# A change to a kernel

A Trainium2 kernel in raw Bass. Each change is traced through the code before it is run; then its result is given, and at the end why.

## The inputs

From the reference program:

~~~python
D_MODEL = 2048
BATCH = 1
SEQ = 256
DEPTH = 1
MEM_LEN = 256
DA_HEADS = 4
DA_HEAD_DIM = 128
DA_V_DIM = 2 * DA_HEAD_DIM
RET_HEADS = 4
RET_QK_DIM = 128
RET_V_DIM = 256
MIX_WIDTH = DA_HEADS * DA_V_DIM + RET_HEADS * RET_V_DIM
COL_SIZES = (
    DA_HEADS * 2 * DA_HEAD_DIM,
    DA_HEADS * 2 * DA_HEAD_DIM,
    DA_HEADS * DA_V_DIM,
    RET_HEADS * RET_QK_DIM,
    RET_HEADS * RET_QK_DIM,
    RET_HEADS * RET_V_DIM,
    RET_HEADS * RET_V_DIM,
)
IN_COLS = sum(COL_SIZES)
XATTN_HEADS = 4
XATTN_HEAD_DIM = D_MODEL // XATTN_HEADS
D_FF = ((8 * D_MODEL + 3 * 256 - 1) // (3 * 256)) * 256
BLOCK = 128
CHUNK = 128
NORM_EPS = 1e-6
NEG_INF = -1e30
HEAD_DIM = 128
N_Q_HEADS = 8
N_KV_HEADS = 2
GQA_GROUP = N_Q_HEADS // N_KV_HEADS
ATTN_WIDTH = N_Q_HEADS * HEAD_DIM
KV_WIDTH = N_KV_HEADS * HEAD_DIM
WINDOW = 128
SPAN = BLOCK + 2 * WINDOW
N_BUCKETS = 32
MAX_DISTANCE = 128
POOL_SIZES = (2, 4, 8, 16)
N_POOL_GROUPS = len(POOL_SIZES)
POOL_WIDTH = D_MODEL // 2
def setup_inputs(seed=0):
    out = dict(first_inputs(seed))
    for name, value in second_inputs(seed + 1).items():
        if name != "x":
            out[name + "_2"] = value
    return out
def setup_inputs(seed=0):
    import zlib
    import numpy as np
    out = dict(_drawn_inputs(seed))
    spreads = {}
    factors = {'lambda_q1': 6.964,
     'da_subln_g': 5.821,
     'norm_x_g': 8.0,
     'norm_mem_g': 8.0,
     'norm_ffn_g': 4.614,
     'norm_f_g': 2.869,
     'rel_bias_table_2': 8.0,
     'b_ada_2': 2.758,
     'pre_norm_g_2': 8.0,
     'post_norm_g_2': 41.553,
     'attn_sink_2': 8.0,
     'pool_scale_2': 24.238,
     'w_branch_attn_2': 3.903,
     'b_merge_2': 64.0}
    for name, (base, spread) in spreads.items():
        noise = np.random.default_rng([zlib.crc32(name.encode()), seed]).standard_normal(out[name].shape)
        drawn = base * np.exp(spread * noise) if base else spread * noise
        out[name] = __import__('jax').numpy.asarray(drawn.astype(out[name].dtype))
    for name, factor in factors.items():
        out[name] = (out[name] * factor).astype(out[name].dtype)
    return out
~~~

## The kernel

This version passes the check below. Parts that the changes do not touch are left out, as marked.

~~~python
import math
from collections import deque, namedtuple
from contextlib import ExitStack
import numpy as np
import concourse.bass as bass
from concourse import mybir
F32 = mybir.dt.float32
F32R = mybir.dt.float32r
ALU = mybir.AluOpType
ACT = mybir.ActivationFunctionType
AX_X = mybir.AxisListType.X
D = 2048
S = 256
P = 128
PW = 512
EPS = 1e-6
NEG = -1e30
RAWS = 8
HALVES = 4
# ... lines 20 to 24 left out
def shape_constants():
# ... lines 26 to 42 left out
    for g, w in enumerate((2, 4, 8, 16)):
        lo, hi = np.clip(s - w // 2, 0, S), np.clip(s + w // 2, 0, S)
# ... lines 45 to 64 left out
Entry = namedtuple("Entry", "item add minus nth")
Step = namedtuple("Step", "n p c hf tiles form start end made job taken snap aside")
PRODUCTS = {"M3": (0, 0, True, 1, 0), "M5": (0, 1, True, 1, 1), "M1": (1, 1, False, 0, 0),
            "M2": (1, 0, False, 1, 0), "M6": (1, 1, True, 0, 0), "M7": (1, 1, True, 0, 1), "M4": (1, 1, False, 1, 1)}
READ = ("M5", "M1", "M6", "M7")
# ... lines 70 to 77 left out
SIGNALS = (
    "raw0", "raw1", "raw2", "raw3", "raw4", "raw5", "raw6", "raw7", "hi", "lo", "lo_pool", "half", "t0_end", "ada",
# ... lines 80 to 87 left out
    "t_sum", "snap", "snap_v", "pre", "fin", "gated", "hh",
# ... lines 89 to 92 left out
class Bank:
    def __init__(self, ap, full, free):
        self.ap, self.full, self.free, self.fills = ap, full, free, {}
    def fill(self, what):
        assert what not in self.fills
# ... lines 98 to 101 left out
class Jobs:
    def __init__(self):
        self.queue = deque()
    def start(self, job):
        self.queue.append(job)
# ... lines 107 to 114 left out
def pause(n):
    for _ in range(n):
        yield
def panel_groups(a):
    def rows(version, n, first=0):
        return tuple((j * PW, (version, first + j)) for j in range(n))
    def pairs(table):
# ... lines 122 to 129 left out
    groups = ones(table[:2]) + pairs(table[2:])
    for kind, w, met in (("o", w_o, rows("mix", 4)), ("xk", a["w_xk"][0], mem), ("xv", a["w_xv"][0], mem),
                         ("xq", a["w_xq"][0], rows("hx", 4)), ("xo", a["w_xo"][0], rows("xo", 4))):
        groups += pairs([Panel(kind, j, w, j * PW, met, None) for j in range(4)])
    for first, n, down in ((0, 4, "d"), (4, 4, "d"), (8, 3, "e")):
        for i in range(first, first + n):
            groups.append((Panel("g", i, a["w_gate"][0], i * PW, rows("hf", 4), None),
                           Panel("u", i, a["w_up"][0], i * PW, rows("hf", 4), None)))
        h = tuple((i * PW, ("h", i)) for i in range(first, first + n))
        done = first if down == "d" else 0
        table = [Panel(down, done + j, a["w_down"][0], j * PW, h, "last" if (down, j) == ("e", 3) else None)
                 for j in range(4)]
        groups += pairs(table) if down == "d" else pairs(table[:2]) + ones(table[2:])
    groups.append((Panel("kv", 0, w2, 1024, mod, "first"),))
    groups += pairs([Panel(kind, i, w2, col, mod, None) for kind, i, col in (
        ("q", 0, 0), ("ga", 0, 1536), ("q", 1, 512), ("ga", 1, 2048), ("pu", 0, 2560), ("gp", 0, 3584),
        ("pu", 1, 3072), ("gp", 1, 4096))])
    groups += pairs([Panel("m", 2 * n + b, a["w_merge_2"][0], b * D + n * PW, mod, None)
                     for n in range(4) for b in range(2)])
    for n in range(4):
        groups.append((Panel("ba", n, a["w_branch_attn_2"][0], n * PW, rows("ya", 2), None),))
        groups.append((Panel("bp", n, a["w_branch_pool_2"][0], n * PW, rows("yp", 2), None),))
    table = [Panel("out", j, a["w_out_2"][0], j * PW, rows("mg", 4), "last" if j == 3 else None) for j in range(4)]
    return groups + pairs(table[:2]) + ones(table[2:])
# ... lines 154 to 157 left out
class Stream:
    def __init__(self, groups):
        self.panels = [p for g in groups for p in g]
        self.index = {(p.kind, p.i): i for i, p in enumerate(self.panels)}
# ... lines 162 to 170 stand in the diff
                sets = (1 - self._set,)
                self._single(p)
            else:
                sets = (1 - self._set, self._set)
                self._pair(p, p + 1)
            for i, b in enumerate(sets):
# ... lines 177 to 183 stand in the diff
            self.last_of_item[entry.item] = n
# ... lines 185 to 208 stand in the diff
        self.steps.append(Step(n, p, c, hf, tiles, form, start, end, made, job, taken, snap, aside))
        if taken:
            self._done = n + 1
        if end:
            self.end[p] = n + 1
    def _single(self, p):
        panel = self.panels[p]
        n = 2 * len(panel.rows)
# ... lines 217 to 225 stand in the diff
        order = ([(h, (0, 1)) for h in range(a)] + [(h, (t,)) for t in range(2) for h in range(a, b)]
                 + [(h, (0, 1)) for h in range(b, n)])
        for h, tiles in order:
            self._step(base + h, p, h // 2, h % 2, tiles, start=(h == 0), end=(h == n - 1), taken=(1 in tiles))
    def _pair(self, f, s):
        q = len(self.pairs)
        self.role[f], self.role[s] = (0, q), (1, q)
        chunks = len(self.panels[f].rows)
        b22, b12, b11, b21 = (self._item(*which) for which in ((f, 0, 1), (f, 0, 0), (s, 0, 0), (s, 0, 1)))
        todo = iter([(c, hf) for c in range(1, chunks) for hf in range(2)])
        at = {}
        def normal(p, c, hf, **more):
            n = self._entry(self._item(p, c, hf))
            self._step(n, p, c, hf, tiles=(0, 1), end=(c == chunks - 1 and hf == 1), **more)
        def product(form, place, add=None, minus=False, **more):
# ... lines 241 to 248 stand in the diff
            normal(f, *next(todo), snap=("s1", q))
            product("M6", b22, b12)
            product("M2", b21, start=True, snap=("v", q))
            normal(f, *next(todo))
            normal(f, *next(todo))
        else:
            product("M2", b21, start=True, snap=("s1", q))
            product("M6", b22, b12)
            normal(f, *next(todo), snap=("v", q))
        product("M7", b11, b22, minus=True)
        normal(f, *next(todo), snap=("s3", q))
# ... lines 260 to 273 stand in the diff
        for i, st in enumerate(self.steps):
            key = self.panels[st.p].rows[st.c][1]
            uses = [(key, place_of(*key))]
            if st.form and PRODUCTS[st.form][2]:
                uses = [(form_of(key), "forms_" + place_of(*key)[0] if key[0] != "mg" else "forms_b")]
            for what, at in uses:
                last[what] = st.n + 1
                self.last_step[what] = i
                if lies.get(at, what) != what:
# ... lines 283 to 288 stand in the diff
        return n + 1 - (len(self.pool_halves) if n >= self.pool_halves.stop else 0)
    def fills(self, p):
        return self.bset[p], self.nth[p]
def form_of(key):
    return f"h{key[1]}" if key[0] == "h" else key[0]
def build_program(nc, a, out):
    with ExitStack() as ctx:
# ... lines 296 to 298 left out
        raw = sb("raw", [P, RAWS, 1024])
        whi = sb("whi", [P, HALVES, 1024], F32R)
        wlo = sb("wlo", [P, HALVES, 1024], F32R)
        at = {"a": (sb("ah", [P, 16, S], F32R), sb("al", [P, 16, S], F32R)),
# ... lines 303 to 314 left out
        scratch = nc.dram_tensor("rel_bias_rows", [8, P, 512], F32, kind="Internal").ap()
# ... lines 316 to 318 left out
                ap = ap.rearrange("p (a b) -> p a b", a=dims[0])
            return ap
        ps = [ctx.enter_context(nc.psum_tensor(f"ps{i}", [P, 512], F32)) for i in range(8)]
        T = [Bank(ps[4 + b], s[f"t{b}_full"], s[f"t{b}_free"]) for b in range(2)]
# ... lines 323 to 328 stand in the diff
            return s[f"ev{stream.bset[p]}{t}"], stream.nth[p]
        def ev_before(p, t):
            return s[f"ev{stream.bset[p]}{t}"], stream.nth[p] - 1
        def side_of(p, t):
            which = 2 * role[p][0] + t
            return None if which == 3 else side[:, which, :]
        def side_op(p):
            return ALU.add if role[p][0] else ALU.subtract
        def by_bank(p):
            return (1, 0) if role.get(p, (0, 0))[0] else (0, 1)
        def nth_of(kinds, paired):
            some = [p for p in range(len(panels)) if panels[p].kind in kinds and (p in role or not paired)]
            return {p: i for i, p in enumerate(some)}
        scaled_nth, gate_nth, added_nth = nth_of(SCALED, True), nth_of(GATES, False), nth_of(ADDED, True)
        def side_taken(p, t):
            if panels[p].kind in ADDED:
                panel, q = role[p]
                own = sum(2 - role[o][0] for o in added_nth if o < p)
                return s["pre"], own + t + 1
            return ev(p, t)
        def gate_done(p, t):
            if side_of(p, t) is None:
                return ev(p, t)
            return s["gated"], sum(2 - role[o][0] for o in gate_nth if o < p) + t + 1
# ... lines 353 to 355 left out
        def z(n):
            zcol[0] += n
            assert zcol[0] <= ZCOLS
# ... lines 359 to 362 left out
        ss_x, ss_2, ss_3, ss_m, ssf, ssg, sso = (z(8) for _ in range(7))
        ss_d, ss_e = [z(2) for _ in range(4)], [z(2) for _ in range(4)]
        sums = {name: z(2) for name in ("x", "r2", "r3", "mem", "out0", "out1")}
# ... lines 366 to 370 left out
        d_nm, d_rs, d_rr, d_cf = ([z(4) for _ in range(4)] for _ in range(4))
        c_nm, c_nms, c_rs, c_rr = ([z(2) for _ in range(4)] for _ in range(4))
        w_nm, w_nm2, w_rs, w_es, w_tot, w_rr = ([z(2) for _ in range(8)] for _ in range(6))
# ... lines 374 to 377 left out
        PR, AA, AAT = region(22, 3, 2, 384), region(25, 1.5), region(26.5, 1.5)
# ... lines 379 to 386 left out
        GF, ACC = region(0, 8), [region(8, 8), region(32, 8)]
# ... lines 388 to 395 left out
        SIG = [region(4 * k, 4, 2, PW) for k in range(8)]
        MGT = SIG[::2]
        BB = [region(24, 2), region(26, 2)] * 3 + [region(40, 2), region(42, 2)]
        ACG, PG = region(32, 8), [region(40, 2), region(42, 2)]
        BG = [region(12, 2), region(14, 2)] * 2
        OO = [SIG[k] for k in (0, 2, 4, 7)]
# ... lines 402 to 405 left out
        ada_v = a["w_ada_2"][0].rearrange("(p k) n -> p k n", k=16)
# ... lines 407 to 425 left out
        def hi_lo(key):
            name, c = place_of(*key)
            return [buf[:, 4 * c:4 * c + 4, :] for buf in at[name]]
# ... lines 429 to 439 left out
        def tensor_program(e):
# ... lines 441 to 556 left out
            def cross_head(h, p):
# ... lines 558 to 582 left out
                for b in range(2):
                    take(A[b], f"xo{h}")
                    for dd in range(2):
                        for k in range(2):
                            c0 = h * PW + (2 * b + dd) * 128
# ... lines 588 to 599 left out
            def column_sums(g):
                yield
                e.wait_ge(s["ada"], 32 * (g + 1))
# ... lines 603 to 704 left out
            def gate_rows():
                e.wait_ge(s["ada"], 96)
# ... lines 707 to 780 left out
            for i, st in enumerate(stream.steps):
                for n in range(made, min(st.made, stream.total)):
                    for item in stream.ada_before.get(n, ()):
                        _, g, k, hf = stream.items[item]
# ... lines 785 to 797 left out
                if st.form in ("M6", "M4"):
                    e.wait_ge(s["snap"], 3 * q + (2 if st.form == "M6" else 3))
# ... lines 800 to 802 left out
                slot = st.n % HALVES
# ... lines 804 to 807 left out
                for kk, t in order:
                    if t not in begun:
                        begun.add(t)
                        if onto_s5 and t == 1:
                            e.wait_ge(s["snap"], 3 * q + 1)
                        elif st.start and stream.nth[st.p] > 1:
                            e.wait_ge(*ev_before(st.p, t))
                    first = st.start and kk == 0
                    if st.form is None:
                        (xh, xl), k, tokens = hi_lo(key), 2 * st.hf + kk, slice(t * P, (t + 1) * P)
                    else:
                        _, _, summed, pair, tile = PRODUCTS[st.form]
# ... lines 820 to 839 left out
        def scalar_program(e):
# ... lines 841 to 843 left out
            def done(ins, name):
                count[name] += 1
                ins.then_inc(s[name], 1)
                return count[name]
# ... lines 848 to 852 left out
            def split(bank, b, label, key, cols=None):
                hi = two(hi_lo(key)[0], b)
# ... lines 855 to 909 left out
            def snapshot(what, q):
                form, place = {"s5": ("M5", (0, 0)), "s1": ("M1", (1, 0)), "s3": ("M7", (0, 1))}[what]
                pair, at = stream.pairs[q]
                panel, t = PRODUCTS[form][:2]
                e.wait_ge(s["half"], at[form] + 1)
                if q:
                    e.wait_ge(*side_taken(stream.pairs[q - 1][0][place[0]], place[1]))
                done(e.activation(side_of(pair[place[0]], place[1]), bank_of(pair[panel], t)[:, :], ACT.Copy), "snap")
            def copy_turned(label, dst):
                e.wait_ge(T[0].full, T[0].n(label))
                e.activation(two(dst, 0), T[0].ap[:, :], ACT.Copy).then_inc(T[0].free, 1)
            def wait_sum(p, t):
                if panels[p].stagger == "last" and t == 0:
                    e.wait_ge(s["t0_end"], 1 if panels[p].kind == "e" else 2)
# ... lines 924 to 941 left out
            def plain(p, dst):
                wait_sum(p, 0)
                e.activation(dst[:, 0, :], bank_of(p, 0)[:, :], ACT.Copy).then_inc(ev(p, 0)[0], 1)
            def sigmoids(p, dst, sg, root):
# ... lines 946 to 951 left out
                for t in by_bank(p):
                    by = 1.0 if root is None else root_col[root][:, t:t + 1]
                    src = bank_of(p, t)[:, :]
                    if side_of(p, t) is not None:
                        e.wait_ge(*ev(p, t))
                        src = dst[:, t, :]
                    done(e.activation(sg[:, t, :], src, ACT.Sigmoid, scale=by), "sig")
                yield
            def split_x(j):
                hi, _ = hi_lo(("x", j))
# ... lines 962 to 988 left out
            def diff_head(h):
# ... lines 990 to 999 left out
                e.activation(AAT, T[0].ap[:, 0:384], ACT.Copy).then_inc(T[0].free, 1)
# ... lines 1001 to 1026 left out
            def split_mem(j):
                hi, _ = hi_lo(("mem", j))
# ... lines 1029 to 1043 left out
            def cross_head(h):
# ... lines 1045 to 1055 left out
                e.activation(PTC.rearrange("p a b -> p (a b)"), T[0].ap[:, :], ACT.Copy).then_inc(T[0].free, 1)
# ... lines 1057 to 1060 left out
            def rel_rows():
# ... lines 1062 to 1064 left out
                e.activation(VR, A[0].ap[:, :], ACT.Copy).then_inc(A[0].free, 1)
# ... lines 1066 to 1075 left out
            def scale_chunk(j, t):
                e.wait_ge(s["r"], root_n(f"rr{t}"))
                before = mod_order.index((j, t)) - 4
# ... lines 1079 to 1099 left out
            def modulated(j, t, following):
# ... lines 1101 to 1107 left out
                before = tmp_before(j, t)
                if before:
                    e.wait_ge(s[f"mod{before[1]}"], before[0] + 1)
# ... lines 1111 to 1121 left out
            def turn_k3():
                e.wait_ge(T[0].full, T[0].n("k3"))
                e.activation(KT3.rearrange("p a b -> p (a b)"), T[0].ap[:, :], ACT.Copy).then_inc(T[0].free, 1)
# ... lines 1125 to 1129 left out
            def window_head(h):
# ... lines 1131 to 1138 left out
                e.activation(PT3.rearrange("p a b -> p (a b)"), T[0].ap[:, :], ACT.Copy).then_inc(T[0].free, 1)
# ... lines 1140 to 1145 left out
            def pool_job(i):
                for b in range(2):
                    e.wait_ge(T[b].full, T[b].n(f"pl{i}"))
                    e.activation(two(PLT, b), T[b].ap[:, :], ACT.Copy).then_inc(T[b].free, 1)
# ... lines 1150 to 1161 left out
            def out_square(p, j, t):
                wait_sum(p, t)
                src = bank_of(p, t)[:, :]
                if p in role and side_of(p, t) is not None:
                    e.wait_ge(*ev(p, t))
                    src = OO[j][:, t, :]
                square(src, sso[:, 4 * t + j:4 * t + j + 1], "sqo")
# ... lines 1169 to 1172 left out
            def last_out(p, t):
# ... lines 1174 to 1177 left out
                done(e.activation(o, o, ACT.Copy, scale=root_col[f"out{t}"][:, 0:1]), "last_act")
            def begin(p, t):
                kind, i = panels[p].kind, panels[p].i
# ... lines 1181 to 1241 left out
                elif kind == "ba" and i == 2:
                    jobs.start(pause(4))
                elif kind == "bp":
# ... lines 1245 to 1261 left out
            def make(upto):
                nonlocal made
                while made < min(upto, stream.total):
                    n, made = made, made + 1
                    for item in stream.ada_before.get(n, ()):
                        _, g, k, hf = stream.items[item]
                        if g < 2 and (k, hf) == (15, 1):
                            jobs.start(pause(3))
                    item, add, _, nth = stream.entries[n]
# ... lines 1271 to 1281 stand in the diff
            e.dma_start(ident[:, :], a["c_ident"]).then_inc(s["ident"], 16)
            for _ in split_x(0):
                make(2)
            for _ in split_x(1):
                pass
# ... lines 1287 to 1295 stand in the diff
                if st.end and panels[st.p].stagger == "last" and i + 1 < len(stream.steps):
                    make(stream.steps[i + 1].made)
                if st.end:
                    begin(st.p, st.tiles[0])
                after(i, panels[st.p].rows[st.c][1])
            jobs.finish()
            aside.finish()
        def vector_program(e):
            jobs, aside = Jobs(), Jobs()
            count = {name: 0 for name in SIGNALS}
            def done(ins, name="dve"):
                count[name] += 1
                ins.then_inc(s[name], 1)
                return count[name]
            def after_own(n):
                e.wait_ge(s["dve"], n)
            def mean(name, src, n, total, given=None):
                col = mean_col[name][:, 0:n]
                if given is not None:
                    after_own(done(e.tensor_reduce(src, given, AX_X, ALU.add)))
                done(e.tensor_scalar(col, src, 1.0 / total, EPS, ALU.mult, ALU.add), "ms")
            def mean_of(name, squares, ss):
                yield
                e.wait_ge(s[squares], 8)
                mean(name, sums[name], 2, D, by_tile(ss))
# ... lines 1321 to 1323 left out
            def split(bank, b, label, key, cols=None):
                hi, lo = (two(part, b) for part in hi_lo(key))
                e.wait_ge(s["st_hi"], st_count[label, b])
                if cols is None:
                    ins = e.tensor_tensor(lo, bank.ap[:, :], hi.bitcast(F32), ALU.subtract)
                else:
                    for k in range(2):
                        sl = slice(k * 256, k * 256 + 256)
                        ins = e.scalar_tensor_tensor(lo[:, sl], bank.ap[:, sl], cols[2 * b + k],
                                                     hi[:, sl].bitcast(F32), ALU.mult, ALU.subtract)
# ... lines 1334 to 1342 left out
            def low_of_kept(name, key):
                e.wait_ge(s["a_hi"], TURNED.index(name) + 1)
                hi, lo = hi_lo(key)
                done(e.tensor_tensor(lo, AF[name], hi.bitcast(F32), ALU.subtract), "a_lo")
            def make_forms(name):
# ... lines 1348 to 1361 left out
                hi, lo = forms_of(name)
                done(e.tensor_tensor(lo, AF[name], hi.bitcast(F32), ALU.subtract), "f_lo")
                yield
            def add_side(p, t, dst, src):
                return e.tensor_tensor(dst, src, side_of(p, t), side_op(p))
            def wait_side(p, t):
                panel, q = role[p]
                if (panel, t) == (0, 0):
                    e.wait_ge(s["snap_v"], q + 1)
                else:
                    e.wait_ge(s["snap"], 3 * q + (2 if panel else 3))
# ... lines 1373 to 1376 left out
            def difference(q):
                (f, second), at = stream.pairs[q]
                e.wait_ge(s["half"], at["M6"] + 1)
                e.wait_ge(s["snap"], 3 * q + 1)
                v = side_of(f, 0)
                done(e.tensor_tensor(v, bank_of(second, 1)[:, :], v, ALU.subtract), "snap_v")
            def add_ahead(q):
                for p in stream.pairs[q][0]:
                    if p not in added_nth:
                        continue
                    i = panels[p].i
                    if panels[p].kind == "m":
                        e.wait_ge(s[f"b_merge{i % 2}"], 16 * (i // 2 + 1))
                    for t in range(2 - role[p][0]):
                        wait_side(p, t)
                        if panels[p].kind == "m":
                            dst, src = SIG[i][:, t, :], BB[i]
                        else:
                            dst = src = X[:, t, i % 4 * PW:(i % 4 + 1) * PW]
                        done(add_side(p, t, dst, src), "pre")
# ... lines 1397 to 1400 left out
            def wait_sum(p, t):
                if panels[p].stagger == "last" and t == 0:
                    e.wait_ge(s["t0_end"], 1 if panels[p].kind == "e" else 2)
# ... lines 1404 to 1422 left out
            def gate_product(p, dst, sg, root):
                for t in by_bank(p):
                    count["sig"] += 1
                    e.wait_ge(s["sig"], count["sig"])
                    src = bank_of(p, t)[:, :]
                    if side_of(p, t) is not None:
                        e.wait_ge(*ev(p, t))
                        src = dst[:, t, :]
# ... lines 1431 to 1440 left out
            def residual(p, j):
                wait_sum(p, 1)
                if p in role:
                    e.wait_ge(*side_taken(p, 1 - role[p][0]))
# ... lines 1445 to 1447 left out
            def split_x(j):
                hi, lo = hi_lo(("x", j))
# ... lines 1450 to 1481 left out
            def diff_head(h, hl):
# ... lines 1483 to 1498 left out
                for q, sl in ((0, slice(0, 128)), (1, slice(128, 384))):
                    first = done(e.tensor_scalar(AA[:, sl], PR[:, 0, sl], rr[:, q:q + 1], None, ALU.mult))
                    after_own(max(coef, first))
# ... lines 1502 to 1541 left out
            def split_mem(j):
                hi, lo = hi_lo(("mem", j))
                for k in range(4):
                    e.wait_ge(s["mem_hi"], 4 * j + k + 1)
                    done(e.scalar_tensor_tensor(lo[:, k, :], MTT[j][:, k, :], gcols("nmem", j)[k],
                                                hi[:, k, :].bitcast(F32), ALU.mult, ALU.subtract), "mem_lo")
                yield
            def mem_stats():
                for _ in range(4):
                    yield
                e.wait_ge(s["m_sq"], 8)
                mean("mem", sums["mem"], 2, D, by_tile(ss_m))
# ... lines 1554 to 1579 left out
            def rel_rows():
                e.wait_ge(s["tbl"], 16)
                e.wait_ge(s["tbl_zero"], 2)
                done(e.tensor_copy(TBX.rearrange("p (h r) -> p h r", h=8),
                                   tbl[:, :].unsqueeze(2).broadcast_to([P, 8, 16])), "tbx")
                for _ in range(4):
# ... lines 1586 to 1595 stand in the diff
                    e.wait_ge(s["ada"], 32 * g + 2 * k + hf - 1)
                    done(e.scalar_tensor_tensor(acc, src, csilu[:, k:k + 1], acc, ALU.mult, ALU.add), "ada")
                if g < 2 and (k, hf) == (15, 1):
                    jobs.start(column_sums(g))
            def column_sums(g):
                dst, key = ((shift, "shift"), (scale, "scale"))[g]
                yield
                for b in range(4):
                    bank, label = T[b % 2], f"acc{g}_{b}"
# ... lines 1605 to 1609 left out
                e.wait_ge(T[1].free, T[1].n(f"acc{g}_3"))
# ... lines 1611 to 1617 left out
            def gate_rows():
                for j in range(4):
                    sl, bank = ACG[:, j * PW:(j + 1) * PW], A[j % 2]
# ... lines 1621 to 1643 left out
            def scale_chunk(j, t):
                e.wait_ge(s["r"], root_n(f"rr{t}"))
                before = mod_order.index((j, t)) - 4
                if before >= 0:
                    jb, tb = mod_order[before]
# ... lines 1649 to 1651 left out
            def last_down(p, t):
                xs, x3 = X[:, t, 3 * PW:], HH[:, t, :]
                one = slice(t, t + 1)
# ... lines 1655 to 1659 left out
                done(e.tensor_reduce(g3[:, one], ssg[:, 4 * t:4 * t + 3], AX_X, ALU.add))
                e.wait_ge(s["sqf"], 6 + t + 1)
                after_own(done(e.tensor_reduce(m1[:, one], ssf[:, 4 * t:4 * t + 4], AX_X, ALU.add)))
                after_own(done(e.tensor_scalar(m1[:, one], m1[:, one], 1.0 / D, EPS, ALU.mult, ALU.add)))
                after_own(done(e.scalar_tensor_tensor(em[:, one], m1[:, one], EPS * D, g3[:, one], ALU.mult, ALU.add)))
                e.wait_ge(s["sqg"], 6 + t + 1)
                col = mean_col[f"rr{t}"][:, one]
                after_own(done(e.tensor_tensor(col, ssg[:, 4 * t + 3:4 * t + 4], em[:, one], ALU.add)))
# ... lines 1668 to 1673 left out
                for i, (j, tt) in enumerate(order):
# ... lines 1675 to 1678 left out
            def modulated(j, t, following):
# ... lines 1680 to 1684 left out
                before = tmp_before(j, t)
                if before:
                    e.wait_ge(s[f"mod{before[1]}"], before[0] + 1)
# ... lines 1688 to 1693 left out
                hi, lo = (part[:, :, t * P:(t + 1) * P] for part in hi_lo(("mod", j)))
                done(e.tensor_tensor(lo, tmp, hi.bitcast(F32), ALU.subtract), f"mod{t}")
# ... lines 1696 to 1745 left out
            def merge_gate(p, i):
                wait_sum(p, 1)
                e.wait_ge(*side_taken(p, 1 - role[p][0]))
# ... lines 1749 to 1768 left out
            def out_product(p, j, t):
                e.wait_ge(s["sqo"], 2 * j + t + 1)
                src, by = bank_of(p, t)[:, :], ACG[:, j * PW:(j + 1) * PW]
# ... lines 1772 to 1789 left out
            def begin(p, t):
                kind, i = panels[p].kind, panels[p].i
# ... lines 1792 to 1867 left out
                elif kind == "ba":
# ... lines 1869 to 1871 left out
                elif kind == "bp":
# ... lines 1873 to 1876 left out
                elif kind == "out" and i < 3:
                    if p in role:
                        for tt in range(2 - role[p][0]):
# ... lines 1880 to 1892 left out
            made = 0
            def make(upto):
                nonlocal made
                while made < min(upto, stream.total):
# ... lines 1897 to 1926 stand in the diff
            for _ in split_x(0):
                make(2)
            for _ in split_x(1):
                pass
            for job in (split_x(2), split_x(3), make_forms("x"), pause(3), x_stats()):
                jobs.start(job)
            for i, st in enumerate(stream.steps):
                make(st.made)
                if st.snap and st.snap[0] == "v":
                    difference(st.snap[1])
                if st.aside is not None:
                    aside.start(add_ahead(st.aside))
                aside.step()
                if st.job:
                    jobs.step()
                if st.end and panels[st.p].stagger == "last" and i + 1 < len(stream.steps):
# ... lines 1943 to 1945 left out
                after(i, panels[st.p].rows[st.c][1])
            jobs.finish()
            aside.finish()
        def pool_program(e):
# ... lines 1950 to 1952 left out
            def root(name, of, src, dst):
                e.wait_ge(s["ms"], mean_n(of))
                n = src.shape[-1]
                e.tensor_tensor(dst, src, mhalf[:, 0:n], ALU.pow).then_inc(s["r"], 1)
            def root_of(name, n=2):
                root(name, name, mean_col[name][:, 0:n], root_col[name][:, 0:n])
            def final_roots(t):
                one = slice(t, t + 1)
                root(f"rr{t}", f"rr{t}", mean_col[f"rr{t}"][:, one], root_col[f"rr{t}"][:, one])
                root(f"r1{t}", f"rr{t}", m1[:, one], root_col[f"r1{t}"][:, one])
            def low_parts(upto):
# ... lines 1964 to 1970 stand in the diff
            def load_bias(g):
                for hl in range(4):
                    for t in range(2):
                        src = bass.AP(scratch.tensor, (4 * g + hl) * P * 512 + 256 - 128 * t, [[511, P], [1, S]])
                        e.dma_start(BH[:, (2 * hl + t) * S:(2 * hl + t + 1) * S], src).then_inc(s[f"bh{g}"], 16)
# ... lines 1976 to 1989 left out
            for i, k in enumerate(("lambda_q1", "lambda_k1", "lambda_q2", "lambda_k2")):
# ... lines 1991 to 2053 left out
            for t in range(2):
                root_of(f"out{t}", 1)
                o, xs = OO[3][:, t, :], X[:, t, 3 * PW:]
                e.wait_ge(s["last_act"], t + 1)
                e.wait_ge(s["x_out"], 8)
# ... lines 2059 to 2077 stand in the diff
                    e.wait_ge(s["ada"], 32 * g + 2 * k + hf + 1)
                else:
                    if i in stream.last_sum_of:
                        e.wait_ge(s["t_sum"], stream.last_sum_of[i])
                    n = stream.last_of_item[i]
# ... lines 2083 to 2091 stand in the diff
                    if j < 3:
                        e.wait_ge(s["prod"], 3 * t + j + 1)
                    else:
                        e.wait_ge(s["last_pool"], t + 1)
                    e.dma_start(out_v[:, t, j * PW:(j + 1) * PW], OO[j][:, t, :]).then_inc(s["out"], 16)
# ... lines 2097 to 2100 left out
        def _(e):
            tensor_program(e)
        @block.scalar
        def _(e):
            scalar_program(e)
        @block.vector
        def _(e):
            vector_program(e)
        @block.gpsimd
        def _(e):
            pool_program(e)
        @block.sync
        def _(e):
            sync_program(e)
def kernel(**inputs):
# ... lines 2116 to 2119 left out
    for name, value in list(inputs.items()) + list(layouts(inputs).items()) + list(shape_constants().items()):
# ... lines 2121 to 2127 left out
~~~

## The check

Each version is built for the chip and then run in the instruction-level simulator with its race detector on. The run must end, and the outputs must be finite and agree with the reference within bounds. A version can fail by a data race, a semaphore race, a deadlock, NaN or inf, wrong values, a read of memory that it has not written, or a refusal by the build. The simulator fills memory that was never written with NaN and refuses most reads of bytes that still belong to an earlier tile. The race detector takes semaphore waits and drains, with what follows from them, as order. Queue order serves between TensorE's matmuls and transposes, except in the row-tile case below; on another engine it does not order a compute instruction's write after an earlier compute instruction's read, whatever the distance. It also counts as data races, when nothing orders them, two engines on one PSUM bank and 32-partition quadrant, reads included; two matmuls from different row tiles of one tiling mode into one bank and quadrant; and two Pool instructions in which different Q7 cores both read or both write the same 16 partitions, the cores being counted from each operand's start partition. A wait on an engine's compute instruction covers its earlier compute instructions. Most reads of SBUF or PSUM bytes last written under another tensor's name are refused, padding included.

## Change 1, to the kernel above

~~~diff
--- before.py
+++ after.py
@@ -162,9 +162,10 @@
         self.items, self.entries, self.steps, self.ada_before = [], [], [], {}
         self.end, self.bset, self.nth, self.role, self.pairs = {}, {}, {}, {}, []
         self.pool_halves = range(0)
-        self._ada, self._done, self._set, self.sums = [], 0, 1, 0
-        self._early = [(g, k) for g in range(2) for k in range(16)]
-        self._late = [(2, k) for k in range(16)]
+        self._done, self._set, self.sums = 0, 1, 0
+        self.sums_before = {}
+        self._early = [(g, k, hf) for g in range(2) for k in range(16) for hf in range(2)]
+        self._late = [(2, k, hf) for k in range(16) for hf in range(2)]
         p, used = 0, [0, 0]
         for group in groups:
             if len(group) == 1:
@@ -177,7 +178,7 @@
                 used[b] += 1
                 self.bset[p + i], self.nth[p + i] = b, used[b]
             self._set, p = sets[-1], p + len(group)
-        assert not self._early and not self._late and not self._ada
+        assert not self._early and not self._late
         self.total = len(self.entries)
         self.last_of_item, self.last_sum_of = {}, {}
         for n, entry in enumerate(self.entries):
@@ -185,24 +186,19 @@
             if entry.add is not None:
                 self.last_sum_of[entry.add] = entry.nth
         self._places()
+        self._loads()
     def _item(self, p, c, hf):
         self.items.append(("w", p, c, hf))
         return len(self.items) - 1
-    def _load_ada(self, todo, n):
-        for _ in range(n):
-            if todo:
-                row = todo.pop(0)
-                for hf in range(2):
-                    self._ada.append(len(self.items))
-                    self.items.append(("ada", *row, hf))
+    def _add_ada(self, todo):
+        if todo:
+            self.ada_before[len(self.entries)] = [len(self.items)]
+            self.items.append(("ada", *todo.pop(0)))
     def _entry(self, item, add=None, minus=False):
         if add is not None:
             self.sums += 1
         self.entries.append(Entry(item, add, minus, self.sums))
-        n = len(self.entries) - 1
-        if self._ada:
-            self.ada_before[n], self._ada = self._ada, []
-        return n
+        return len(self.entries) - 1
     def _step(self, n, p, c, hf, tiles, form=None, start=False, end=False, job=True, taken=True, snap=None,
               aside=None):
         made = self._done + HALVES
@@ -217,9 +213,9 @@
         base = len(self.entries)
         for c in range(len(panel.rows)):
             for hf in range(2):
+                if c == 1 and panel.kind in ("ba", "bp"):
+                    self._add_ada(self._late)
                 self._entry(self._item(p, c, hf))
-            if c == 1 and panel.kind in ("ba", "bp"):
-                self._load_ada(self._late, 1)
         if panel.stagger == "first":
             self.pool_halves = range(base, base + n)
         a, b = {"first": (0, HALVES), "last": (n - HALVES, n), None: (n, n)}[panel.stagger]
@@ -241,8 +237,8 @@
             at[form] = n = self._entry(place, add, minus)
             panel, tile, _, half, _ = PRODUCTS[form]
             self._step(n, (f, s)[panel], 0, half, (tile,), form, **more)
+        product("M5", b12, b11, start=True, job=False)
         product("M3", b22, start=True, job=False)
-        product("M5", b12, b11, start=True, job=False)
         normal(f, *next(todo), snap=("s5", q))
         product("M1", b11, start=True, job=False)
         if chunks == 4:
@@ -260,14 +256,15 @@
         product("M4", b21, b22, aside=q)
         for c, hf in todo:
             normal(f, c, hf)
-        for c in range(1, chunks):
-            for hf in range(2):
-                normal(s, c, hf)
-            if self.panels[s].kind in ("u", "d") and c > (1 if self.panels[s].kind == "u" else 0):
-                self._load_ada(self._early, 1)
-            elif self.panels[s].kind == "m":
-                self._load_ada(self._late, 1)
+        todo = {"u": self._early, "d": self._early, "m": self._late}.get(self.panels[s].kind, [])
+        for i, (c, hf) in enumerate((c, hf) for c in range(1, chunks) for hf in range(2)):
+            if i < {"d": 5, "m": 6}.get(self.panels[s].kind, 4):
+                self._add_ada(todo)
+            normal(s, c, hf)
         self.pairs.append(((f, s), at))
+        for form, n in (("M5", at["M5"] - 2), ("M6", at["M3"] + 1), ("M7", at["M1"] + 2),
+                        ("M4", max(at["M2"], at["M6"]) + 1)):
+            self.sums_before[n] = at[form]
     def _places(self):
         last, before, lies = {}, {}, {}
         self.last_step = {}
@@ -283,6 +280,28 @@
                     before[what] = lies[at]
                 lies[at] = what
         self.free = {what: last[before[what]] if what in before else 0 for what in last}
+    def _loads(self):
+        first, last = {}, {}
+        def used(item, when):
+            first[item] = min(first.get(item, when), when)
+            last[item] = max(last.get(item, when), when)
+        for n, entry in enumerate(self.entries):
+            used(entry.item, (n, 2))
+            for item in self.ada_before.get(n, ()):
+                used(item, (n, 0))
+            if n in self.sums_before:
+                added = self.entries[self.sums_before[n]]
+                for item in (added.item, added.add):
+                    used(item, (n, 1))
+        self.loads = sorted(range(len(self.items)), key=lambda i: first[i])
+        self.place, self.nth_load, self.before = {}, {}, {}
+        holds, loaded = [None] * RAWS, [0] * RAWS
+        for item in self.loads:
+            at = min(range(RAWS), key=lambda r: (-1, 0) if holds[r] is None else last[holds[r]])
+            assert holds[at] is None or last[holds[at]] < first[item]
+            loaded[at] += 1
+            self.place[item], self.nth_load[item], self.before[item] = at, loaded[at], holds[at]
+            holds[at] = item
     def lo_count(self, n):
         if n in self.pool_halves:
             return n - self.pool_halves[0] + 1
@@ -323,6 +342,10 @@
         A = [Bank(ps[6 + b], s[f"a{b}_full"], s[f"a{b}_free"]) for b in range(2)]
         stream = Stream(panel_groups(a))
         panels, index, role = stream.panels, stream.index, stream.role
+        def place(item):
+            return raw[:, stream.place[item], :]
+        def loaded(item):
+            return s[f"raw{stream.place[item]}"], 16 * stream.nth_load[item]
         def bank_of(p, t):
             return ps[2 * stream.bset[p] + t]
         def ev(p, t):
@@ -1271,11 +1294,10 @@
                     if add is not None:
                         e.wait_ge(s["t_sum"], nth)
                     else:
-                        e.wait_ge(s[f"raw{item % RAWS}"], 16 * (item // RAWS + 1))
+                        e.wait_ge(*loaded(item))
                     if n >= HALVES:
                         e.wait_ge(s["half"], n - HALVES + 1)
-                    done(e.activation(whi[:, n % HALVES, :], raw[:, item % RAWS, :], ACT.Copy),
-                         "hi")
+                    done(e.activation(whi[:, n % HALVES, :], place(item), ACT.Copy), "hi")
             e.wait_ge(s["mhalf"], 1)
             squares[:] = "act", done(e.activation(junk[:, 0:4], mhalf, ACT.Copy), "act")
             e.dma_start(G[:, 0:VEC_N], a["columns"]).then_inc(s["cols"], 16)
@@ -1287,9 +1309,11 @@
             for job in (split_x(2), split_x(3), make_forms("x"), pause(3), x_stats()):
                 jobs.start(job)
             for i, st in enumerate(stream.steps):
-                if st.snap and st.snap[0] != "v":
+                if st.snap and st.snap[0] in ("s1", "s3"):
                     snapshot(*st.snap)
                 make(st.made)
+                if st.form == "M3":
+                    snapshot("s5", role[st.p][1])
                 aside.step()
                 if st.job:
                     jobs.step()
@@ -1586,10 +1610,10 @@
                     yield
             def add_ada(item):
                 _, g, k, hf = stream.items[item]
-                acc, src = (ACC + [ACG])[g][:, hf * 1024:(hf + 1) * 1024], raw[:, item % RAWS, :]
+                acc, src = (ACC + [ACG])[g][:, hf * 1024:(hf + 1) * 1024], place(item)
                 if (g, k, hf) == (0, 0, 0):
                     e.wait_ge(s["csilu"], 1)
-                e.wait_ge(s[f"raw{item % RAWS}"], 16 * (item // RAWS + 1))
+                e.wait_ge(*loaded(item))
                 if k == 0:
                     done(e.tensor_scalar(acc, src, csilu[:, 0:1], None, ALU.mult), "ada")
                 else:
@@ -1897,30 +1921,24 @@
                     n, made = made, made + 1
                     for item in stream.ada_before.get(n, ()):
                         add_ada(item)
+                    if n in stream.sums_before:
+                        sum_weights(stream.sums_before[n])
                     if n in stream.pool_halves:
                         continue
-                    if n in sums_before:
-                        sum_weights(sums_before[n])
                     src = place(stream.entries[n].item)
                     e.wait_ge(s["hi"], n + 1)
                     done(e.tensor_tensor(wlo[:, n % HALVES, :], src, whi[:, n % HALVES, :].bitcast(F32), ALU.subtract),
                          "lo")
-            def place(item):
-                return raw[:, item % RAWS, :]
             def sum_weights(n):
                 item, add, minus, nth = stream.entries[n]
                 assert nth == count["t_sum"] + 1
-                for loaded in (item, add):
-                    e.wait_ge(s[f"raw{loaded % RAWS}"], 16 * (loaded // RAWS + 1))
+                for one in (item, add):
+                    e.wait_ge(*loaded(one))
                 if count["lo"]:
                     e.wait_ge(s["lo"], count["lo"])
                 if count["t_sum"]:
                     e.wait_ge(s["t_sum"], count["t_sum"])
                 done(e.tensor_tensor(place(item), place(add), place(item), ALU.subtract if minus else ALU.add), "t_sum")
-            sums_before = {}
-            for _, at in stream.pairs:
-                sums_before |= {at["M3"]: at["M5"], at["M5"]: at["M6"], at["M1"] + 2: at["M7"],
-                                max(at["M2"], at["M6"]) + 1: at["M4"]}
             done(e.memset(tbl[:, :], 0.0), "tbl_zero")
             e.wait_ge(s["tbl_zero"], 1)
             done(e.memset(tbl[32:33, :], 1.0), "tbl_zero")
@@ -1964,7 +1982,7 @@
                 while made[0] < upto:
                     n = stream.pool_halves[made[0]]
                     made[0] += 1
-                    src = raw[:, stream.entries[n].item % RAWS, :]
+                    src = place(stream.entries[n].item)
                     e.wait_ge(s["hi"], n + 1)
                     e.tensor_tensor(wlo[:, n % HALVES, :], src, whi[:, n % HALVES, :].bitcast(F32),
                                     ALU.subtract).then_inc(s["lo_pool"], 1)
@@ -2059,19 +2077,18 @@
                 e.tensor_tensor(o, o, xs, ALU.add).then_inc(s["last_pool"], 1)
         def sync_program(e):
             def load(i):
-                slot, kind = i % RAWS, stream.items[i][0]
-                if i >= RAWS:
-                    wait_taken(i - RAWS)
-                if kind == "w":
+                if stream.before[i] is not None:
+                    wait_taken(stream.before[i])
+                if stream.items[i][0] == "w":
                     _, p, kc, hf = stream.items[i]
                     r0, col = panels[p].rows[kc][0] + hf * 256, panels[p].col
                     src = panels[p].w[r0:r0 + 256, col:col + PW].rearrange("(k p) n -> p k n", p=P)
-                    dst = raw[:, slot, :].rearrange("p (k n) -> p k n", k=2)
+                    dst = place(i).rearrange("p (k n) -> p k n", k=2)
                 else:
                     _, g, k, hf = stream.items[i]
                     c0 = g * D + hf * 1024
-                    src, dst = ada_v[:, k, c0:c0 + 1024], raw[:, slot, :]
-                e.dma_start(dst, src).then_inc(s[f"raw{slot}"], 16)
+                    src, dst = ada_v[:, k, c0:c0 + 1024], place(i)
+                e.dma_start(dst, src).then_inc(loaded(i)[0], 16)
             def wait_taken(i):
                 if stream.items[i][0] == "ada":
                     _, g, k, hf = stream.items[i]
@@ -2083,9 +2100,9 @@
                     e.wait_ge(s["lo_pool" if n in stream.pool_halves else "lo"], stream.lo_count(n))
             for j in range(4):
                 e.dma_start(XT[j], xT_v[:, 4 * j:4 * j + 4, :]).then_inc(s[f"xt{j}"], 16)
-                load(2 * j)
-                load(2 * j + 1)
-            for i in range(8, len(stream.items)):
+                for i in stream.loads[2 * j:2 * j + 2]:
+                    load(i)
+            for i in stream.loads[8:]:
                 load(i)
             for t in range(2):
                 for j in range(4):
~~~

### Trace

1. Hunks in order.
 - `Stream.__init__`: ada rows become single halves, 64 early and 32 late; `sums_before` moves in.
 - `_add_ada` queues one half before the next entry; `_single` places it per half.
 - `_pair`: M5 now precedes M3, ada halves come before normal halves of `s` in the u, d and m pairs, and the `sums_before` keys change.
 - `_loads`: raw slots and load order come from first and last uses, not `item % RAWS`.
 - `place`/`loaded`: shared helpers over `raw` and the `raw0..7` semaphores.
 - Scalar: `hi` uses them; the s5 snapshot moves to the M3 step.
 - Vector: `add_ada`, `make` and `sum_weights` use them, and the sum moves above the pool `continue`.
 - Pool and sync: the same slot tables, with sync loading in `stream.loads` order.

2. Ada counts. Does `assert not self._early and not self._late` hold? There are 11 g/u pairs with 4 halves each, 44. There are four d pairs with 5 each, 20. The total is 64, exactly the early list (2·16·2); `e` is not in the dict. Late: four m pairs with 6 each give 24, then ba0, bp0, ba1 and bp1 give 2 each, reaching 32; later calls find `if todo` false. Each call is followed by an entry, so no key points past the end, and no two calls share one key.

3. Entry numbering in a pair, relative to its base. Four chunks: M5 0, M3 1, N 2, M1 3, N 4, M6 5, M2 6, N 7, N 8, M7 9, N 10, M4 11, N 12, then `s` 13..18. Three chunks: M5 0, M3 1, N 2, M1 3, M2 4, M6 5, N 6, M7 7, N 8, M4 9, N 10, `s` 11..14. Sum keys: M5 at -2, M6 at 2, M7 at 5, M4 at 7 (or 6 for three chunks). They ascend in `nth` order, so `assert nth == count["t_sum"] + 1` holds. A single precedes the first pair, so -2 is never negative there; it falls in a previous panel's tail and collides with no other key.

4. Are the sums safe in place?
 - M5 writes b12 from b11 + b12, after both `loaded` waits; nothing else has read b12.
 - M6 writes b22 before the low part of entry 2. `e.wait_ge(s["lo"], count["lo"])` covers M3's low part, which itself waited for `hi` of M3, so both readers of b22 are done.
 - M7 writes b11 at key 5. M1's `hi` and `lo` (entry 3) are covered likewise, and M5's read of b11 is covered by the `t_sum` wait.
 - M4 writes b21 after M2 (entry 6 or 4), reading the b22 that M6's sum left.
 The scalar engine's `hi` of a summed entry waits `t_sum`, and that entry's `lo` waits `hi`. Every read and write is chained.

5. The first pair after `kv` has its M5 key on the last of kv's eight halves, which is in `pool_halves`. Would the sum be skipped? `if n in stream.sums_before` now stands before `continue`, so it runs.

6. Slots. `_loads` marks an entry at (n,2), a sum's two operands at (n,1), ada at (n,0). In a pair the long-lived items are b22, b12, b11 and b21; a normal half or an ada half lives for one tick. At most five are live at once against eight slots, so `assert holds[at] is None or last[holds[at]] < first[item]` closes. The first eight loads find empty slots, matching the four `xt` rounds of two.

7. Can the in-order load queue deadlock? A load waits for its slot's former item, whose last use is earlier than the new item's first. Everything needed to reach that use has an earlier or equal first use and sorts ahead. Example at kv: order kv0..kv6, b12, b11, kv7. b12 can take the preceding panel's slot and b11 kv0's, needing `lo_pool` 1, while the vector engine asks for them only at kv's step for half 4. No cycle appears.

8. Does `wait_taken` cover all readers of the old item? An ada item waits `32 * g + 2 * k + hf + 1`, its own count. A weight waits its last `t_sum` as an addend and then `lo` or `lo_pool` of its last entry. Those low parts waited for `hi`, so the scalar read is covered. b12 after M6's sum and b22 after M4's sum are in `last_sum_of`. The wait `16 * nth_load` can be met only by that slot's own loads, since the next load is issued after these consumers; no semaphore race. The Trainium skill's DMA page says only the full 16 means that all the data landed, and one load per slot is in flight.

9. Snapshot s5. At M3's step the scalar engine makes entries up to 4; `hi` of 4 waits for entry 0's half, that is M5. Then it waits `at["M5"] + 1` and copies bank (f, 1). M3 writes tile 0 of f, another bank, so could the copy meet a matmul? The skill's PSUM page makes engines collide on the same bank and quadrant only. The next write to tile 1 is N 2, guarded by `if onto_s5 and t == 1: e.wait_ge(s["snap"], 3 * q + 1)`. How `onto_s5` is set is left out; N 2 still carries the s5 snap. Snap counts stay s5, s1, s3 per pair, so 3q+1 is right. `role[st.p][1]` for panel f gives q.

10. Does the earlier snapshot block the scalar engine on its own later work? It waits `side_taken` of the previous pair's f, tile 0. M5 and M3 both have `job=False`, so no job step was lost by moving it; only one `aside.step()` lies between. For ADDED kinds the `pre` increments come from the vector engine's aside, started at M4 of the previous pair, seven or more steps earlier. `hi` of entry 4 needs nothing from N 2. Nothing circular is printed.

11. M5 before M3 in PSUM: both carry `start=True`, on tiles 1 and 0, and each waits `ev_before(st.p, t)` for its own bank. With no job step between the two, taking tile 1 first asks for no evacuation that an in-between job would supply. Waits for activation forms on first use are in omitted lines 785 to 802.

12. Earlier ada writes. The first write of `ACC` moves from entry 17 to entry 13 of u0's pair. It follows `lo` of entry 12, which waited `hi` 12, which waited half 9; that covers older TensorE, scalar and vector accesses of the region. `add_ada` waits `32 * g + 2 * k + hf - 1`, the prior add to the same half. The scale rows now finish at u10's fourth half, entry 16, made around step 13. Scalar `pause(3)` suggests about four job steps, so `column_sums` can finish before u10 ends at 18 and its h10 job begins; the e pair first needs h10 at its step 8. Starts stay aligned on the three engines, since all test `(15, 1)` at the same entry.

13. Forecast. No fault is found in the printed lines. The riskiest access is the in-place sum of M6 into b22 one entry after M3, closed by `e.wait_ge(s["lo"], count["lo"])`; next is the early s5 snapshot, closed by the wait on `at["M5"] + 1` and the `snap` wait before N 2. What remains is omitted form waits and region reuse around the later `column_sums`. A pass is expected.

Verdict before the run: it passes the check (chance of passing: 85 in 100).

### Result

The version passed the check. It also gave the right result on a Trainium2 chip.

## Why change 1 passed

A near version deadlocked:

~~~text
DeadlockException: Deadlock detected!
simulate(): machine quiescent with 7 timeline(s) still parked — deadlock:
  Core 0: DVE waits for PE, PE waits for DVE.
  Core 0: DVE is stuck at I-18951 (TensorTensor, kernel.py:1647): s_a0_full (Sem118) is 29 and must be >= 30. PE I-10227 (Matmult, kernel.py:733) would add 1, but comes 1 instruction after I-10226, where PE is stuck; 1 more instruction would add to it.
  Core 0: PE is stuck at I-10226 (EventSemaphore, just before kernel.py:733): s_ada (Sem113) is 92 and must be >= 96. DVE I-18973 (TensorScalarPtr, kernel.py:1621) would add 1, but comes 14 instructions after I-18951, where DVE is stuck; 3 more instructions would add to it.
[cut]
~~~

From that version to this one:

~~~diff
--- before.py
+++ after.py
@@ -259,5 +259,5 @@
         todo = {"u": self._early, "d": self._early, "m": self._late}.get(self.panels[s].kind, [])
         for i, (c, hf) in enumerate((c, hf) for c in range(1, chunks) for hf in range(2)):
-            if i < (5 if self.panels[s].kind == "d" else 4):
+            if i < {"d": 5, "m": 6}.get(self.panels[s].kind, 4):
                 self._add_ada(todo)
             normal(s, c, hf)
~~~

The fragile place is where the third ada group ends. The tensor engine's `gate_rows` runs `e.wait_ge(s["ada"], 96)`, and the vector engine issues those adds from `make`, in the same queue as its own `gate_rows`. If that job waits on the tensor engine before the last adds are issued, neither can go on.

`_late` holds 32 halves. With `"m": 6`, four m pairs take 24, and ba0, bp0, ba1 and bp1 take two each. So add 96 is keyed to bp1's last half. The kernel before spent 12 rows on m and four on the same singles, keyed no earlier.

The near version gave m four each, 16 in all, so the eight singles were all needed, down to bp3. Its message has `s_ada` at 92: 64 + 16 + 12, that is, through bp2. The four missing adds are ba3's and bp3's, matching "3 more instructions would add to it". DVE is stuck on `s_a0_full`, 14 instructions before the next add, likely in its `gate_rows`. The job's start is left out; scalar `pause(4)` at ba2 fits. The deciding rule comes from the code and the message: an in-order queue must not wait on work that needs its own later instruction.

The trace in hindsight. The forecast was right, but no step tests when the late group ends against `gate_rows`. Step 2 counts 24 + 8 = 32 correctly and stops at the total; step 7 tests only the load queue, and step 12 only the early group.

Step 5 is false: "on the last of kv's eight halves". The key is `at["M5"] - 2`, the seventh; it is still in `pool_halves`, so its conclusion stands. Step 7 is false: "kv0..kv6, b12, b11, kv7". The sums' operands sort at (6,1), before kv6, so the order is kv0..kv5, b12, b11, kv6, kv7, and both operands can take the preceding panel's slots. Its "only at kv's step for half 4" is false too: with `made = self._done + HALVES`, the vector engine reaches entry 6, and the sum, at half 3's tile 1 step.

Steps 9, 11, 12 and 13 leaned on omitted lines. The pass settles their form-wait, `onto_s5` and `column_sums` doubts in the simulator.

To carry over. When a change redistributes accumulations that an engine issues between other work, check not only that the total comes out but that the last one is issued before that same engine's queue waits on a consumer of the full count.
